# A change to a kernel

A Trainium2 kernel in raw Bass. Each change is traced through the code before it is run; then its result is given, and at the end why.

## The inputs

From the reference program:

~~~python
D_MODEL = 1024
BATCH = 1
SEQ = 256
DEPTH = 2
HEAD_DIM = 64
SB_HEADS = (3 * D_MODEL) // (8 * HEAD_DIM)
FOX_HEADS = (3 * D_MODEL) // (8 * HEAD_DIM)
SB_DIM = SB_HEADS * HEAD_DIM
FOX_DIM = FOX_HEADS * HEAD_DIM
POOL_WINDOWS = (2, 4, 8, 16)
POOL_DIM = D_MODEL // 4
POOL_GROUP = POOL_DIM // len(POOL_WINDOWS)
MIX_DIM = SB_DIM + FOX_DIM + POOL_DIM
SPLIT_POINTS = [SB_DIM, 2 * SB_DIM, 3 * SB_DIM,
                3 * SB_DIM + FOX_DIM, 3 * SB_DIM + 2 * FOX_DIM, 3 * SB_DIM + 3 * FOX_DIM,
                3 * SB_DIM + 3 * FOX_DIM + FOX_HEADS]
C_IN = 3 * SB_DIM + 3 * FOX_DIM + FOX_HEADS + POOL_DIM
Q_BLOCK = 128
MEM_LEN = 256
XA_HEADS = 4
XA_HEAD_DIM = D_MODEL // XA_HEADS
D_FF = ((8 * D_MODEL // 3 + 255) // 256) * 256
N_EXPERTS = 8
TOP_K = 2
MOE_BLOCK = 256
N_DENSE = (DEPTH + 1) // 2
N_MOE = DEPTH // 2
EPS = 1e-6
kernel_name = 'hymba_sb_fox_pool_moe_trunk'
_drawn_inputs = setup_inputs
def setup_inputs(seed: int = 0) -> dict:
    key = jax.random.key(seed)
    ks = jax.random.split(key, 26)
    f32 = jnp.float32
    def nrm(k, shape, fan_in):
        return jax.random.normal(k, shape, f32) * (fan_in ** -0.5)
    def gain(k, shape):
        return 1.0 + 0.05 * jax.random.normal(k, shape, f32)
    return {
        'x': jax.random.normal(ks[0], (BATCH, SEQ, D_MODEL), f32),
        'mem': jax.random.normal(ks[1], (BATCH, MEM_LEN, D_MODEL), f32),
        'mix_norm_pre': gain(ks[2], (DEPTH, D_MODEL)),
        'mix_norm_post': gain(ks[3], (DEPTH, D_MODEL)),
        'w_in': nrm(ks[4], (DEPTH, D_MODEL, C_IN), D_MODEL),
        'b_forget': 2.0 + 0.5 * jax.random.normal(ks[5], (DEPTH, FOX_HEADS), f32),
        'pool_w': nrm(ks[6], (DEPTH, len(POOL_WINDOWS), POOL_GROUP, POOL_GROUP), POOL_GROUP),
        'pool_scale': 1.0 + 0.1 * jax.random.normal(ks[7], (DEPTH, POOL_DIM), f32),
        'w_out': nrm(ks[8], (DEPTH, MIX_DIM, D_MODEL), MIX_DIM),
        'xa_norm_pre': gain(ks[9], (DEPTH, D_MODEL)),
        'xa_norm_post': gain(ks[10], (DEPTH, D_MODEL)),
        'mem_norm': gain(ks[11], (DEPTH, D_MODEL)),
        'xa_wq': nrm(ks[12], (DEPTH, D_MODEL, D_MODEL), D_MODEL),
        'xa_wkv': nrm(ks[13], (DEPTH, D_MODEL, 2 * D_MODEL), D_MODEL),
        'xa_wo': nrm(ks[14], (DEPTH, D_MODEL, D_MODEL), D_MODEL),
        'ffn_norm_pre': gain(ks[15], (DEPTH, D_MODEL)),
        'ffn_norm_post': gain(ks[16], (DEPTH, D_MODEL)),
        'dense_w_gate': nrm(ks[17], (N_DENSE, D_MODEL, D_FF), D_MODEL),
        'dense_w_up': nrm(ks[18], (N_DENSE, D_MODEL, D_FF), D_MODEL),
        'dense_w_down': nrm(ks[19], (N_DENSE, D_FF, D_MODEL), D_FF),
        'router_w': nrm(ks[20], (N_MOE, D_MODEL, N_EXPERTS), D_MODEL),
        'moe_w_gate': nrm(ks[21], (N_MOE, N_EXPERTS, D_MODEL, D_FF), D_MODEL),
        'moe_w_up': nrm(ks[22], (N_MOE, N_EXPERTS, D_MODEL, D_FF), D_MODEL),
        'moe_w_down': nrm(ks[23], (N_MOE, N_EXPERTS, D_FF, D_MODEL), D_FF),
    }
def setup_inputs(seed=0):
    import zlib
    import numpy as np
    out = dict(_drawn_inputs(seed))
    spreads = {}
    factors = {}
    for name, (base, spread) in spreads.items():
        noise = np.random.default_rng([zlib.crc32(name.encode()), seed]).standard_normal(out[name].shape)
        drawn = base * np.exp(spread * noise) if base else spread * noise
        out[name] = __import__('jax').numpy.asarray(drawn.astype(out[name].dtype))
    for name, factor in factors.items():
        out[name] = (out[name] * factor).astype(out[name].dtype)
    return out
~~~

## The kernel

This version passes the check below. Parts that the changes do not touch are left out, as marked.

~~~python
from contextlib import ExitStack, nullcontext
import numpy as np
import concourse.bass as bass
from concourse import mybir
ALU = mybir.AluOpType
ACT = mybir.ActivationFunctionType
AX_X = mybir.AxisListType.X
F32 = mybir.dt.float32
F32R = mybir.dt.float32r
I32 = mybir.dt.int32
U32 = mybir.dt.uint32
P = 128
D = 1024
SEQ = 256
DEPTH = 2
# ... lines 16 to 44 left out
QUARTER = P // 4
# ... lines 46 to 49 left out
GROUPS = 4
# ... lines 51 to 56 left out
MOST = {0: QUARTER, 1: HALF_BLOCK, 2: P, **WIDE_SLOTS}
# ... lines 58 to 83 left out
C_IDENT, C_EPS, C_FIRST = 0, 128, 132
# ... lines 85 to 92 left out
def of_step(s):
    return 2 if s < WIDE_STEPS - 1 else 1
def in_stream():
    order = []
    for u, (_, start, stop) in enumerate(UNITS):
        for s in range(start, stop):
            for kind in ("gate", "up"):
                order += [(u, kind, s, i) for i in range(of_step(s))]
            if s > start:
                order += [(u, "down", s - 1, i) for i in range(of_step(s - 1))]
        order += [(u, "down", stop - 1, i) for i in range(of_step(stop - 1))]
# ... lines 104 to 108 left out
def piece(u, kind, s, i=0):
    return PLACE_OF[u, kind, s, i]
def is_last(u, s):
    return s == UNITS[u][2] - 1
ROWS_AT = {WIDE_STEPS: {(1, "up"): 0, (2, "up"): 1, (3, "up"): 2, (4, "up"): 3, (5, "up"): "spread"},
           WIDE_STEPS // 2: {(0, "up"): 0, (1, "up"): 1, (1, "out"): 2, (2, "up"): 3, (2, "mid"): "spread"}}
def rows_at(u, s, where):
    _, start, stop = UNITS[u]
    what = ROWS_AT[stop - start].get((s - start, where))
    return None if u + 1 == COUNT_UNITS and what != "spread" else what
def lay_out(given):
# ... lines 120 to 133 left out
        at = slice(n * FFC, (n + 1) * FFC)
# ... lines 135 to 137 left out
    for u, (e, start, stop) in enumerate(UNITS):
        for s in range(start, stop):
            n = of_step(s)
            at = slice(s * WIDE, s * WIDE + n * FFC)
            for i in range(n):
                rows = slice(i * (D // n), (i + 1) * (D // n))
                for kind, name in (("gate", "moe_w_gate"), ("up", "moe_w_up")):
                    put(piece(u, kind, s, i), given[name][0, e][rows, at])
                first = s * WIDE + i * FFC
                put(piece(u, "down", s, i), given["moe_w_down"][0, e][first:first + FFC])
# ... lines 148 to 153 left out
def constants():
# ... lines 155 to 161 left out
    for b in (0, SEQ):
        c[:, C_STRICT + b:C_STRICT + b + P] = i < j
        c[:, C_MIN + b:C_MIN + b + P] = np.where(i < j, 0.0, LOW)
        c[:, C_CAUSAL + b:C_CAUSAL + b + P] = np.where(j <= i, 0.0, LOW)
# ... lines 166 to 171 left out
def build(nc, a, out, consts_dram):
    with ExitStack() as ctx:
        def sb(name, shape, dt=F32):
            return ctx.enter_context(nc.sbuf_tensor(name, shape, dt))
        def sem(name):
            return ctx.enter_context(nc.semaphore(name))
        banks = ctx.enter_context(nc.psum_tensor("banks", [P, BANKS, HALF], F32))
# ... lines 179 to 204 left out
        with ExitStack() as as_parts:
            turned_parts = as_parts.enter_context(nc.sbuf_tensor("turned_parts", [P, 2, GROUPS, P], F32R))
# ... lines 207 to 222 left out
        ident = cst[:, C_IDENT:C_IDENT + P]
# ... lines 224 to 269 left out
        place_g = view(after_heads, 3072, TT, SEQ)
# ... lines 271 to 347 left out
        mixed = sem("mixed")
# ... lines 349 to 351 left out
        hidden_turned = sem("hidden_turned")
        hT_half, hT_ready = sem("hT_half"), sem("hT_ready")
        gpre_in, router_ready = sem("gpre_in"), sem("router_ready")
        row_gained, row_high, row_low = sem("row_gained"), sem("row_high"), sem("row_low")
        x_by_dve = sem("x_by_dve")
        rest_silu, rest_hidden, rest_turned, rest_ready = (
            sem(f"rest_{n}") for n in ("silu", "hidden", "turned", "ready"))
        rest_done, half_done = sem("rest_done"), sem("half_done")
# ... lines 360 to 365 stand in the diff
        chosen_ready = sem("chosen_ready")
        rank_full, rank_ready = sem("rank_full"), sem("rank_ready")
        place_ready, place_g_ready = sem("place_ready"), sem("place_g_ready")
        gathered, x_ready = sem("gathered"), sem("x_ready")
        spread_full, spread_ready = sem("spread_full"), sem("spread_ready")
        sum_full, sum_added = sem("sum_full"), sem("sum_added")
# ... lines 372 to 406 left out
        def split_tile(layer, stage, i):
# ... lines 408 to 412 left out
            for j in range(2):
                d = 2 * i + j
                g = GAIN_OF[stage] + KT * layer + d
                high, low = (mix_high, mix_low) if stage == "xaT" else (x_high, x_low)
                parts.append((high[:, d, :], src[:, j * SEQ:(j + 1) * SEQ], gcols[:, g:g + 1], low[:, d, :]))
# ... lines 418 to 442 left out
        def width(s):
            return of_step(s) * FFC
        def blocks_per_step(s):
            return width(s) // P
        def wait_mixed(eng, c):
            eng.wait_ge(mixed, MIXER + (c - c_moe + 1))
        def step_at(e, s):
            return STEPS + step_of(e, s)
        def step_of(e, s):
            return STEPS_BEFORE[e] + s - UNITS[e][1]
        def blocks_of(groups):
            return 1 if groups < 3 else 2
        def turned_of(s):
            return view(banks[:, 7, :], 0, GROUPS, P)[:, 0:2 * of_step(s), :]
        def turned_wide(s):
            both = banks[:, 4:6, :].rearrange("p a b -> p (a b)")
            return view(both, 0, GROUPS, SEQ)[:, 0:2 * of_step(s), :]
        def halves_at(e, s):
            at = 2 if is_last(e, s) else 0
            return range(at, at + of_step(s))
# ... lines 463 to 468 left out
        def experts(eng, name, do):
            for e in range(COUNT_UNITS):
# ... lines 471 to 475 left out
                if here == 0:
                    eng.br_cond(tokens < QUARTER + 1, f"{name}_class0_{e}", f"{name}_over0_{e}")
# ... lines 478 to 485 left out
        def other_classes(eng, name, do):
            for e in range(COUNT_UNITS):
                tokens, here, before = counts[name][e], STRAIGHT.get(e, 1), chosen_in[name][e]
                def choose(label, classes):
# ... lines 490 to 495 left out
                    choose(f"of{rest}", classes[1:])
# ... lines 497 to 515 left out
        def halves_of_output(dst, blocks):
            if blocks == 1:
# ... lines 518 to 533 left out
        def halves(e, kind, s):
            return [(piece(e, kind, s, i), half) for i in range(of_step(s)) for half in range(2)]
# ... lines 536 to 613 left out
        def _(pool):
# ... lines 615 to 630 left out
            for layer in range(DEPTH):
# ... lines 632 to 635 left out
                for h in range(HEADS):
                    at = decay_rows(h, 32)
                    chain(pool.tensor_scalar(fox_q[at, h, :], ones[at, :], ident[at, at.start + h:at.start + h + 1], None,
# ... lines 639 to 661 left out
            last = DEPTH - 1
            pool.wait_ge(xa_mix, XH * DEPTH)
            pool.dma_start(gpre, a["ffn_norm_pre"][last:last + 1, :].to_broadcast([P, D])).then_inc(gpre_in, 16)
            def gated_places(e):
                n = UNITS[e][0]
                pool.wait_ge(spread_full, e)
                for t in range(TT):
                    g = gate[:, t, n:n + 1]
                    for slots in (slice(0, QUARTER), slice(P, SEQ)):
                        pool.tensor_scalar(place_g[:, t, slots], iota[:, slots], rank[:, t, n:n + 1], g, ALU.is_equal, ALU.mult)
                    for i, again in enumerate(rank_again):
                        slots = slice((i + 1) * QUARTER, (i + 2) * QUARTER)
                        ins = pool.tensor_scalar(place_g[:, t, slots], iota[:, slots], again[:, t, n:n + 1], g,
# ... lines 675 to 688 left out
        def _(act):
# ... lines 690 to 694 left out
            def move(out_, in_, scale=1.0):
                return act.activation(out_, in_, ACT.Copy, scale=scale)
# ... lines 697 to 710 left out
            def rms_part(n, t, block, blocks, src):
                width = D // blocks
# ... lines 713 to 718 left out
                if block < blocks - 1:
# ... lines 720 to 812 left out
            def take_hidden(c, r, n, first=False, last=False):
                act.wait_ge(hidden_ready, n + 1)
                if last:
# ... lines 816 to 823 left out
            def step(layer, c, r, n, ahead=(0, 1, 2), last=False):
# ... lines 825 to 829 left out
                if last:
                    take_hidden(c, r, n, last=True)
                split_next(1)
                if not last:
# ... lines 834 to 845 left out
            def dense(layer, c):
# ... lines 847 to 851 left out
                step(layer, c + MIXER - 4, 0, STEPS - 1, last=True)
                act.preload_act_table_set("natural_log_exp_and_others")
                square_output(layer, c + MIXER - 1)
            def take_rows(e, pair, bank):
                act.wait_ge(gathered, ROW_PAIRS * e + pair + 1)
                both = token_rows[:, e % 2, 2 * pair:2 * pair + 2, :].rearrange("p a b -> p (a b)")
                move(both, banks[:, bank, :]).then_inc(x_ready, 1)
            def expert(e, groups):
                blocks, bank = blocks_of(groups), rows_bank(groups)
                def take_silu(s):
                    wait_mixed(act, piece(e, "gate", s, of_step(s) - 1))
                    if groups == 0:
                        used = slice(0, QUARTER * blocks_per_step(s))
                        ins = act.activation(inner[s % 2][used, 0:P], banks[used, 4, 0:P], ACT.Silu)
                    elif groups == 1:
                        ins = act.activation(inner[s % 2][:, 0:width(s) // 2], banks[:, 4, 0:width(s) // 2], ACT.Silu)
                    elif groups < GROUPS:
                        ins = act.activation(inner[s % 2][:, 0:width(s)], banks[:, 4, 0:width(s)], ACT.Silu)
# ... lines 870 to 885 stand in the diff
                    wait_mixed(act, piece(e, "down", last, of_step(last) - 1))
                    move(*halves_of_output(y_sb, blocks)[0]).then_inc(y_first, 1)
                def take_rest(s):
                    act.wait_ge(rest_done, piece(e, "up", s, of_step(s) - 1) - c_moe + 1)
                    used = slice(0, QUARTER * blocks_per_step(s))
                    act.activation(inner_rest[s % 2][used, :], banks[used, 6, 0:P], ACT.Silu).then_inc(rest_silu, 1)
# ... lines 892 to 894 left out
                            wait_mixed(act, c - 2)
                        else:
                            act.wait_ge(half_done, c - 2 - c_moe + 1)
                    if half == 0:
                        wait_loaded(act, c)
                    move(high_half(c, half), raw_half(c, half)).then_inc(half_high, 1)
# ... lines 901 to 906 stand in the diff
                        act.wait_ge(x_ready, len(FIRST_BY_ACT))
                    else:
                        act.wait_ge(x_ready, ROW_PAIRS * (e + 1))
                    move(rows_high[:, :, :], token_rows[:, e % 2, :, 0:P]).then_inc(rows_high_ready, 1)
                    for c, half in halves(e, "gate", start):
                        make_high(c, half)
                    for s in range(start, stop):
                        ups = halves(e, "up", s)
                        downs = halves(e, "down", s - 1) if s > start else []
# ... lines 916 to 919 left out
                        if s > start:
                            take_turned(s - 1)
                        make_high(*ups[-1])
                        for c, half in downs[:-1]:
                            make_high(c, half)
                        next_rows(s, "up")
                        if s > start:
                            make_high(*downs[-1])
                        if s < last:
# ... lines 929 to 939 stand in the diff
                if groups == 3:
                    return split_expert()
                act.nop().then_inc(rest_silu, stop - start)
# ... lines 943 to 948 stand in the diff
                        next_rows(s, where)
                take_output()
            act.preload_act_table_set("natural_log_exp_and_others")
            act.dma_start(gcols[:, :], a["gains"]).then_inc(vectors_in, 16)
            for layer in range(DEPTH):
                pre(layer, 0)
                if layer == 0:
                    split(0, 0)
                    act.wait_ge(vectors_in, 16)
                    act.nop().then_inc(tile_act, 1)
# ... lines 959 to 1032 left out
        def _(dve):
# ... lines 1034 to 1051 left out
            def move(out_, in_, scale=1.0):
                return dve.tensor_scalar(out_, in_, scale, None, ALU.mult)
            def low(out_, in_, high, gain=None):
                if gain is None:
                    return dve.tensor_tensor(out_, in_, plain(high), ALU.subtract)
                return dve.scalar_tensor_tensor(out=out_, in0=in_, scalar=gain, in1=plain(high), op0=ALU.mult,
                                                op1=ALU.subtract)
            def split(layer, c, r=0):
                dve.wait_ge(high_ready, r * RAW + (c + 1))
                low(low_at(c), raw_at(c), high_at(c)).then_inc(low_ready, 1)
            def take(layer, stage, i):
                n = tile(layer, stage, i)
                if splits(layer, stage):
                    dve.wait_ge(tile_high, highs_before(n) + 1)
                    for high, src, gain, dst in split_tile(layer, stage, i):
                        ins = low(dst, src, high, gain)
# ... lines 1068 to 1097 left out
            def decay(layer):
# ... lines 1099 to 1106 left out
                for h in range(HEADS):
                    dve.tensor_scalar(fox_q[decay_rows(h, 0), h, :], fc, ident[0:HEADS, h:h + 1], None, ALU.mult)
# ... lines 1109 to 1131 left out
            def heads(layer):
                for i in range(1, HEADS + 2):
# ... lines 1134 to 1142 left out
                    if i >= 2 and i % 2 == 1:
                        pair = (i - 3) // 2
                        dve.wait_ge(sb_high, PAIRS * layer + pair + 1)
                        low(mix_low[:, pair, :], head_bank(layer, 7)[:, 0:SEQ], mix_high[:, pair, :]).then_inc(sb_mix, 1)
                        dve.wait_ge(fox_high, PAIRS * layer + pair + 1)
                        low(mix_low[:, PAIRS + pair, :], head_bank(layer, 6)[:, 0:SEQ],
# ... lines 1149 to 1162 left out
            def xa_heads(layer):
                for i in range(2, XH + 2):
# ... lines 1165 to 1169 left out
                    low(mix_low[:, both, :].rearrange("p a b -> p (a b)"), cross_bank(layer, 4 + j % 2),
# ... lines 1171 to 1178 left out
            def take_hidden(n, last=False):
                dve.wait_ge(hT_half, n + 1)
                high, dst = hT_last if last else (hT_high, hT_low)
                low(dst, hidden, high).then_inc(hT_ready, 1)
            def step(layer, c, r, n, ahead=(0, 1, 2), last=False):
# ... lines 1184 to 1186 left out
                if not isinstance(n, int) or n:
                    dve.wait_ge(hT_ready, n)
# ... lines 1189 to 1192 left out
                if last:
                    take_hidden(n, True)
                split_next(1)
                if not last:
# ... lines 1197 to 1218 left out
            def dense(layer, c):
# ... lines 1220 to 1224 left out
                step(layer, c + MIXER - 4, 0, STEPS - 1, last=True)
# ... lines 1226 to 1234 left out
            def expert(e, groups):
                blocks = blocks_of(groups)
                def multiply(s):
                    dve.wait_ge(silu_ready, step_at(e, s) + 1)
                    wait_mixed(dve, piece(e, "up", s, of_step(s) - 1))
                    if groups == 0:
                        used = slice(0, QUARTER * blocks_per_step(s))
# ... lines 1242 to 1249 left out
                def take_turned(s):
                    dve.wait_ge(hidden_turned, step_at(e, s) + 1)
                    if groups == 0:
                        ins = move(turned[:, halves_at(e, s)[0], 0:QUARTER * blocks_per_step(s)],
                                   banks[:, 7, 0:QUARTER * blocks_per_step(s)])
                    elif groups == 1:
                        parts = halves_at(e, s)
                        ins = move(turned[:, parts[0]:parts[-1] + 1, 0:P], turned_of(s)[:, 0:len(parts), :])
                    elif groups == 2:
                        ins = move(turned[:, 0:2 * of_step(s), columns_at(e, s)], turned_of(s))
                    elif groups == 3:
                        dve.wait_ge(turned_high, step_of(e, s) + 1)
                        some = slice(0, blocks_per_step(s))
                        ins = low(turned_parts[:, 1, some, :], turned_of(s), turned_parts[:, 0, some, :])
                    else:
                        ins = move(turned[:, 0:2 * of_step(s), :], turned_wide(s))
                    ins.then_inc(hT_ready, 1)
                start, stop = UNITS[e][1:]
                last = stop - 1
                def take_output():
                    wait_mixed(dve, piece(e, "down", last, of_step(last) - 1))
                    move(*halves_of_output(y_sb, blocks)[1]).then_inc(y_second, 1)
                def add_shares(which):
# ... lines 1273 to 1278 stand in the diff
                    rest = inner_rest[s % 2][used, :]
                    dve.tensor_tensor(rest, rest, banks[used, 6, P:2 * P], ALU.mult).then_inc(rest_hidden, 1)
                def take_rest(s):
                    dve.wait_ge(rest_turned, step_of(e, s) + 1)
                    used = slice(0, QUARTER * blocks_per_step(s))
                    move(turned_rest[:, used], banks[:, 6, 2 * P:3 * P][:, used]).then_inc(rest_ready, 1)
                def make_low(c, half):
# ... lines 1286 to 1288 left out
                    low(low_half(c, half), raw_half(c, half), high_half(c, half)).then_inc(half_low, 1)
                def split_expert():
                    dve.wait_ge(rows_high_ready, e + 1)
                    low(rows_low[:, e % 2, :, 0:P], token_rows[:, e % 2, :, 0:P], rows_high[:, :, :]).then_inc(rows_low_ready, 1)
                    for c, half in halves(e, "gate", start):
                        make_low(c, half)
                    for s in range(start, stop):
                        ups = halves(e, "up", s)
                        downs = halves(e, "down", s - 1) if s > start else []
# ... lines 1298 to 1300 left out
                        if s > start:
                            take_turned(s - 1)
# ... lines 1303 to 1307 left out
                            make_low(c, half)
                        multiply(s)
                        if s > start:
                            make_low(*downs[-1])
                        else:
                            add_shares((2, 3))
# ... lines 1314 to 1323 stand in the diff
                if groups == 3:
                    return split_expert()
                dve.nop().then_inc(rest_hidden, stop - start)
# ... lines 1327 to 1332 stand in the diff
                    if s == start:
                        add_shares((0, 1))
                    multiply(s)
                    if s == start:
                        add_shares((2, 3))
                    if groups == GROUPS:
                        take_turned(s)
                if groups < GROUPS:
                    take_turned(last)
                take_output()
            def route_rows():
# ... lines 1344 to 1347 left out
                for t in range(TT):
                    dve.wait_ge(row_high, t + 1)
                    low(xn_low[:, t, :], xn[:, t, :], xn_high[:, t, :]).then_inc(row_low, 1)
                move(strict_one, strict[:, 0:P])
                chain(move(every_one, ones[:, 0:P]))
            def route():
# ... lines 1354 to 1386 left out
                dve.tensor_scalar(up_to_quarter, counted, QUARTER + 0.5, None, ALU.is_lt)
                chain(dve.tensor_scalar(up_to_half, counted, HALF_BLOCK + 0.5, None, ALU.is_lt))
                for t in range(TT):
                    for again, fits, shift in ((rank_again[0], up_to_quarter, QUARTER), (rank_again[1], up_to_half, HALF_BLOCK)):
# ... lines 1391 to 1393 left out
                for t in range(TT):
                    ins = dve.scalar_tensor_tensor(out=rank_again[2][:, t, :], in0=up_to_quarter, scalar=float(QUARTER),
# ... lines 1396 to 1401 left out
            for layer in range(DEPTH):
# ... lines 1403 to 1410 left out
                low(f_low, w_forget[:, layer, :, :], f_high).then_inc(forget_low, 1)
# ... lines 1412 to 1479 left out
        def _(pe):
            def bank(n):
# ... lines 1482 to 1497 left out
            def keep_busy(dst, times):
                for _ in range(times):
                    pe.transpose(dst[:, 0:P], ident, ident)
            def turn_stage(layer, stage, src, ready, count):
                for t in range(TT):
                    pe.wait_ge(ready, count - TT + t + 1)
                    for i in range(COUNT[stage]):
                        n = tile(layer, stage, i)
                        dst = banks[:, n % BANKS, :] if t else bank(n)
                        for j in range(2):
                            ins = pe.transpose(dst[:, j * SEQ + t * P:j * SEQ + (t + 1) * P],
                                               src[:, t, (2 * i + j) * P:(2 * i + j + 1) * P], ident)
                        if t == TT - 1:
                            ins.then_inc(tile_full, 1)
            def pieces(layer, stage, tokens=None, x=x_parts, turned=None, of=None):
                for i in range(COUNT[stage]) if of is None else of:
# ... lines 1514 to 1523 left out
                    dst = bank(n)[:, 0:FFC]
# ... lines 1525 to 1553 left out
            def heads(layer):
                for i in range(1, HEADS + 2):
                    if 2 <= i < HEADS:
                        head_front(layer, i)
                    if i <= HEADS:
# ... lines 1559 to 1569 left out
                        for m in range(3):
                            ins = pe.transpose(head_bank(layer, 5)[:, m * P:(m + 1) * P],
                                               fox_p[:, j % 2, m * P:(m + 1) * P], ident)
# ... lines 1573 to 1575 left out
                    if i >= 2:
                        j, n = i - 2, HEADS * layer + i - 2
                        out_rows, pairs = own_rows(j), PAIRS * layer + j // 2
                        for kind, b, wt, ready, moved, done in ((0, 7, sb_w, sb_wt, sb_mix, sb_out),
                                                                (1, 6, fox_pT, fox_pt, fox_mix, fox_out)):
                            pe.wait_ge(ready, n + 1)
# ... lines 1582 to 1598 left out
            def xa_heads(layer):
                for i in range(1, XH + 2):
# ... lines 1601 to 1604 left out
                    if i <= XH:
# ... lines 1606 to 1609 left out
                        for m in range(TT):
                            for t in range(TT):
                                ins = pe.transpose(cross_bank(layer, 2 + j % 2)[:, m * SEQ + t * P:m * SEQ + (t + 1) * P],
                                                   x_p[:, j % 2, t * SEQ + m * P:t * SEQ + (m + 1) * P], ident)
# ... lines 1614 to 1645 left out
            def down(c, at, n, begin=False, halves=False):
                wait_parts(c)
                pe.wait_ge(hT_ready, n + 1)
# ... lines 1649 to 1659 left out
            def step(c, at, n, begin=False):
                gate_or_up(c, at, 0, before=n)
                gate_or_up(c + 1, (at + 1) % SPLIT, 1, before=n)
                down(c + 2, (at + 2) % SPLIT, n - 1, begin)
            def gather(e, pair, bank):
                pe.wait_ge(place_ready, TT * (e + 1))
                for d in (2 * pair, 2 * pair + 1):
                    for h, part in enumerate((xn_high, xn_low)):
                        for t in range(TT):
                            ins = pe.matmul(banks[:, bank, d % 2 * SEQ:(d % 2 + 1) * SEQ], part[:, t, d * P:(d + 1) * P],
# ... lines 1670 to 1672 left out
            def share(e, halves):
                pe.wait_ge(spread_ready, e + 1)
                pe.wait_ge(y_first, e + 1)
                pe.wait_ge(y_second, e + 1)
                def add(blocks):
                    for i in halves:
                        t, hh = i // 2, i % 2
                        for m in range(blocks):
                            ins = pe.matmul(banks[:, i, :], spread[:, m, t * P:(t + 1) * P],
                                            y_sb[:, m, hh * HALF:(hh + 1) * HALF], start=(m == 0), stop=(m == blocks - 1))
# ... lines 1683 to 1687 left out
            def expert(e, groups):
                blocks, bank = blocks_of(groups), rows_bank(groups)
                x = token_rows[:, e % 2, :, :]
                start, stop = UNITS[e][1:]
                last = stop - 1
                rows_pending = [None]
                def wait_first_rows(i):
                    pe.wait_ge(x_ready, i + 1)
                    pe.wait_ge(x_by_dve, i + 1)
                    if i:
                        pe.nop().then_inc(x_ready, len(FIRST_BY_DVE))
                def plain_product(dst, stay, move, start, stop):
                    return pe.matmul(dst, stay, move, start=start, stop=stop, skip_group_check=True)
                def columns(half, s):
                    kind, dst = ("gate", "up")[half], banks[:, 4 + half, :]
                    per, w = KT // of_step(s), width(s)
                    for i in range(of_step(s)):
                        c = piece(e, kind, s, i)
# ... lines 1706 to 1709 left out
                        for k in range(per):
                            first, last = i == 0 and k == 0, i == of_step(s) - 1 and k == per - 1
                            if groups == 0:
                                for q in range(blocks_per_step(s)):
                                    ins = plain_product(dst[q * QUARTER:(q + 1) * QUARTER, 0:P], x[:, i * per + k, 0:QUARTER],
                                                        wt[:, k, q * P:(q + 1) * P], first, last)
                            elif groups == 1:
                                for h in range(2):
                                    own = slice(h * HALF_BLOCK, (h + 1) * HALF_BLOCK)
                                    ins = plain_product(dst[own, 0:w // 2], x[:, i * per + k, 0:HALF_BLOCK],
                                                        wt[:, k, h * (w // 2):(h + 1) * (w // 2)], first, last)
                            elif groups == 2:
                                ins = plain_product(dst[:, 0:w], x[:, i * per + k, 0:P], wt[:, k, :], first, last)
                            else:
                                for b in range(blocks):
                                    ins = plain_product(banks[:, 4 + 2 * half + b, 0:w], x[:, i * per + k, b * P:(b + 1) * P],
                                                        wt[:, k, :], first, last)
                        ins.then_inc(mixed, 1)
                def rest_columns(half, s):
                    kind, per = ("gate", "up")[half], KT // of_step(s)
                    for i in range(of_step(s)):
                        c = piece(e, kind, s, i)
# ... lines 1732 to 1735 left out
                        for k in range(per):
                            for q in range(blocks_per_step(s)):
                                ins = plain_product(banks[q * QUARTER:(q + 1) * QUARTER, 6, half * P:(half + 1) * P],
                                                    x[:, i * per + k, P:P + QUARTER], wt[:, k, q * P:(q + 1) * P],
                                                    i == 0 and k == 0, i == of_step(s) - 1 and k == per - 1)
# ... lines 1741 to 1743 left out
                def split_columns(which, s):
                    kind, dst = ("gate", "up")[which], banks[:, 4 + which, 0:width(s)]
                    per = KT // of_step(s) // 2
                    at = 0
                    for c, half in halves(e, kind, s):
                        pe.wait_ge(half_low, half_number(c, half) + 1)
                        w_h, w_l = (view(t, 0, per, width(s)) for t in (high_half(c, half), low_half(c, half)))
                        for k in range(per):
                            ins = product(dst, (rows_high[:, at, :], rows_low[:, e % 2, at, 0:P]), (w_h[:, k, :], w_l[:, k, :]),
# ... lines 1753 to 1760 stand in the diff
                        c = piece(e, "down", s, i)
                        for j in range(FPS):
                            pe.wait_ge(half_low, half_number(c, j) + 1)
                            w_h, w_l = high_half(c, j), low_half(c, j)
                            for hh in range(2):
                                half = slice(hh * HALF, (hh + 1) * HALF)
                                ins = product(banks[:, hh, :], [turned_parts[:, n, 2 * i + j, :] for n in range(2)],
                                              (w_h[:, half], w_l[:, half]), s == start and i == 0 and j == 0, True)
                            count_half(ins, j)
                def turn(s):
                    pe.wait_ge(hidden_ready, step_at(e, s) + 1)
                    if groups == GROUPS:
                        for b in range(blocks):
                            for j in range(blocks_per_step(s)):
                                ins = pe.transpose(turned_wide(s)[:, j, b * P:(b + 1) * P], inner_wide[:, b, j * P:(j + 1) * P],
                                                   ident)
                    else:
                        for j in range((1, of_step(s))[groups] if groups < 2 else blocks_per_step(s)):
                            ins = pe.transpose(turned_of(s)[:, j, :], inner[s % 2][:, j * P:(j + 1) * P], ident)
                    ins.then_inc(hidden_turned, 1)
                def turn_rest(s):
                    pe.wait_ge(rest_hidden, step_of(e, s) + 1)
                    pe.transpose(banks[:, 6, 2 * P:3 * P], inner_rest[s % 2], ident).then_inc(rest_turned, 1)
                def outputs(s, of=None):
                    pe.wait_ge(hT_ready, step_at(e, s) + 1)
                    if e and s == start:
                        pe.wait_ge(sum_added, 4 * e)
                    for i in range(of_step(s)) if of is None else of:
                        c = piece(e, "down", s, i)
# ... lines 1790 to 1792 left out
                        for hh in range(2):
                            half = slice(hh * HALF, (hh + 1) * HALF)
                            if groups == 1:
                                for j in range(FPS):
                                    own = slice(j * HALF_BLOCK, (j + 1) * HALF_BLOCK)
                                    at = halves_at(e, s)
                                    if of_step(s) == 2:
# ... lines 1800 to 1802 left out
                                    ins = plain_product(banks[own, hh, :], stay, wt[:, j, half], first, True)
                            elif groups == 2:
                                for j in range(FPS):
                                    ins = plain_product(banks[:, hh, :], turned[:, 2 * i + j, columns_at(e, s)], wt[:, j, half],
                                                        first and j == 0, True)
                            else:
                                for b in range(blocks):
                                    for j in range(FPS):
                                        ins = plain_product(banks[:, 2 * b + hh, :], turned[:, 2 * i + j, b * P:(b + 1) * P],
                                                            wt[:, j, half], first and j == 0, True)
                        ins.then_inc(mixed, 1)
                def quarter_outputs(s, of=range(2)):
                    pe.wait_ge(hT_ready, step_at(e, s) + 1)
                    if e and s == start:
                        pe.wait_ge(sum_added, 4 * e)
                    for hh in of:
                        for q in range(blocks_per_step(s)):
                            if hh == 0 and q % 2 == 0:
                                wait_loaded(pe, piece(e, "down", s, q // 2))
                            own = slice(q * QUARTER, (q + 1) * QUARTER)
                            wt = view(raw_at(piece(e, "down", s, q // 2)), 0, FPS, D)
                            ins = plain_product(banks[own, hh, :], turned[:, halves_at(e, s)[0], own],
# ... lines 1825 to 1827 left out
                def rest_outputs(s):
                    pe.wait_ge(rest_ready, step_of(e, s) + 1)
                    if e and s == start:
                        pe.wait_ge(sum_added, 4 * e)
                    for i in range(of_step(s)):
                        wait_loaded(pe, piece(e, "down", s, i))
                    for hh in range(2):
                        for q in range(blocks_per_step(s)):
                            own = slice(q * QUARTER, (q + 1) * QUARTER)
                            wt = view(raw_at(piece(e, "down", s, q // 2)), 0, FPS, D)
                            ins = plain_product(banks[own, 2 + hh, :], turned_rest[:, own],
# ... lines 1839 to 1855 stand in the diff
                    if what == "spread":
                        pe.wait_ge(spread_ready, e + 1)
                    elif what is not None:
                        pe.wait_ge(x_ready, ROW_PAIRS * (e + 1) + what + 1)
                def next_rows(s, where):
                    what = rows_at(e, s, where)
                    if what is None:
                        return
# ... lines 1864 to 1870 stand in the diff
                    for s in range(start, stop):
                        if s == start + 1:
                            ahead = pe.mark_branch_hint_location()
                        pe.wait_ge(hT_ready, step_at(e, s))
                        columns(0, s)
                        if e and s == start:
# ... lines 1877 to 1881 left out
                        turn(s)
                        for where in ("up", "out", "mid"):
                            next_rows(s, where)
                    outputs(last)
                    wait_rows_taken()
                    return ahead
                def split_expert():
                    for s in range(start, stop):
                        if s == start + (stop - start) // 2:
                            ahead = pe.mark_branch_hint_location()
                        if s > start:
                            pe.wait_ge(rest_ready, step_of(e, s))
# ... lines 1894 to 1899 left out
                        pe.wait_ge(silu_ready, step_at(e, s))
                        split_columns(0, s)
                        if s > start:
                            wait_rows_taken()
                            turn(s - 1)
                        elif e:
                            share(e - 1, (0, 1))
                        turn_rest(s)
                        split_columns(1, s)
                        if s > start:
                            pe.wait_ge(hT_ready, step_at(e, s - 1) + 1)
                        elif e:
                            share(e - 1, (2, 3))
# ... lines 1913 to 1927 stand in the diff
                if groups == 3:
                    return split_expert()
                pe.nop().then_inc(rest_turned, stop - start)
                pe.nop().then_inc(rest_done, PIECES_BEFORE[e + 1] - PIECES_BEFORE[e])
                pe.nop().then_inc(half_done, PIECES_BEFORE[e + 1] - PIECES_BEFORE[e])
                if groups == GROUPS:
                    return serial_expert()
                which = quarter_outputs if groups == 0 else outputs
                for s in range(start, stop):
                    if s == start + (stop - start) // 2:
                        ahead = pe.mark_branch_hint_location()
                    pe.wait_ge(silu_ready, step_at(e, s))
# ... lines 1940 to 1942 left out
                    if s > start:
                        wait_rows_taken()
                        turn(s - 1)
# ... lines 1946 to 1948 left out
                    if s > start:
                        pe.wait_ge(hT_ready, step_at(e, s - 1) + 1)
                    next_rows(s, "up")
                    if s == last:
                        which(s - 1, range(1))
                        next_rows(s, "mid")
                        wait_rows_taken()
                        turn(s)
# ... lines 1957 to 1960 left out
                which(last)
                return ahead
            pe.wait_ge(ident_in, 16)
            pe.nop().then_inc(tile_full, 1)
            keep_busy(banks[:, 0, :], AT_START)
            for layer in range(DEPTH):
                turn_stage(layer, "mixT", xn, xn_ready, TT * (3 * layer + 1))
                if layer == 0:
                    keep_busy(bank(tile(layer, "u")), BEHIND_TURN)
                pieces(layer, "u", turned="mixT")
                dst = bank(tile(layer, "f"))
# ... lines 1972 to 1982 left out
                for c in range(COUNT["pool"]):
                    pe.matmul(bank(tile(layer, "pool", c))[:, 0:SEQ], poolw[:, layer, c, :], pool_r[:, c, :],
                              start=True, stop=True).then_inc(tile_full, 1)
                pieces(layer, "v", x_parts, of=range(4))
# ... lines 1987 to 1990 left out
                pieces(layer, "v", x_parts, of=range(4, COUNT["v"]))
# ... lines 1992 to 1996 left out
                pieces(layer, "xq", x=mix_parts, of=range(6))
# ... lines 1998 to 2000 left out
                pieces(layer, "xq", x=mix_parts, of=range(6, COUNT["xq"]))
                xa_heads(layer)
                pieces(layer, "xo", mix_parts)
                keep_busy(bank(tile(layer, "ffT")), BEHIND_XO)
                turn_stage(layer, "ffT", xn, xn_ready, TT * (3 * layer + 3))
                c = first_piece(layer) + PIECES
                if layer == 0:
# ... lines 2008 to 2012 left out
                    down(c + MIXER - 1, 2, STEPS - 1, halves=True)
                    pe.nop().then_inc(hidden_turned, STEPS)
# ... lines 2015 to 2062 left out
~~~

## The check

Each version is built for the chip and then run in the instruction-level simulator with its race detector on. The run must end, and the outputs must be finite and agree with the reference within bounds. A version can fail by a data race, a semaphore race, a deadlock, NaN or inf, wrong values, a read of memory that it has not written, or a refusal by the build. The simulator fills memory that was never written with NaN and refuses most reads of bytes that still belong to an earlier tile. The race detector takes semaphore waits and drains, with what follows from them, as order. Queue order serves between TensorE's matmuls and transposes, except in the row-tile case below; on another engine it does not order a compute instruction's write after an earlier compute instruction's read, whatever the distance. It also counts as data races, when nothing orders them, two engines on one PSUM bank and 32-partition quadrant, reads included; two matmuls from different row tiles of one tiling mode into one bank and quadrant; and two Pool instructions in which different Q7 cores both read or both write the same 16 partitions, the cores being counted from each operand's start partition. A wait on an engine's compute instruction covers its earlier compute instructions. Most reads of SBUF or PSUM bytes last written under another tensor's name are refused, padding included.

## Change 1, to the kernel above

~~~diff
--- before.py
+++ after.py
@@ -360,6 +360,7 @@
         half_high, half_low = sem("half_high"), sem("half_low")
         rows_high_ready, rows_low_ready = sem("rows_high_ready"), sem("rows_low_ready")
         turned_high = sem("turned_high")
+        first_high, first_turned = sem("first_high"), sem("first_turned")
         y_first, y_second = sem("y_first"), sem("y_second")
         logits_full = sem("logits_full")
         gap_ready, gap_exp = sem("gap_ready"), sem("gap_exp")
@@ -870,16 +871,16 @@
                     else:
                         ins = act.activation(inner_wide[:, :, 0:width(s)], banks[:, 4:6, 0:width(s)], ACT.Silu)
                     ins.then_inc(silu_ready, 1)
-                def take_spread():
+                def take_spread(at):
                     act.wait_ge(spread_full, e + 1)
                     move(spread[:, 0:blocks, :].rearrange("p a b -> p (a b)"),
-                         banks[:, bank, 0:blocks * SEQ]).then_inc(spread_ready, 1)
+                         banks[:, at, 0:blocks * SEQ]).then_inc(spread_ready, 1)
                 start, stop = UNITS[e][1:]
                 last = stop - 1
                 def next_rows(s, where):
                     what = rows_at(e, s, where)
                     if what == "spread":
-                        take_spread()
+                        take_spread(5 if groups == 3 and where == "mid" else bank)
                     elif what is not None:
                         take_rows(e + 1, what, bank)
                 def take_output():
@@ -901,6 +902,17 @@
                 def take_turned(s):
                     act.wait_ge(hidden_turned, step_at(e, s) + 1)
                     move(turned_parts[:, 0, 0:blocks_per_step(s), :], turned_of(s)).then_inc(turned_high, 1)
+                def take_last_turned():
+                    act.wait_ge(hidden_turned, step_at(e, last) + 1)
+                    if of_step(last) == 2:
+                        move(turned_parts[:, 0, 0:2, :], turned_of(last)[:, 0:2, :]).then_inc(first_high, 1)
+                    else:
+                        move(turned_parts[:, 0, 0:2, :], turned_of(last)).then_inc(turned_high, 1)
+                        act.nop().then_inc(first_high, 1)
+                def take_rest_turned():
+                    act.wait_ge(first_turned, e + 1)
+                    wait_mixed(act, piece(e, "down", last - 1, 1))
+                    move(turned_parts[:, 0, 2:4, :], turned_of(last)[:, 2:4, :]).then_inc(turned_high, 1)
                 def split_expert():
                     if e == 0:
                         act.wait_ge(x_by_dve, len(FIRST_BY_DVE))
@@ -929,11 +941,13 @@
                             for c, half in halves(e, "gate", s + 1):
                                 make_high(c, half)
                         next_rows(s, "out")
+                    take_last_turned()
                     next_rows(last, "mid")
                     downs = halves(e, "down", last)
                     for c, half in downs[:2]:
                         make_high(c, half)
-                    take_turned(last)
+                    if of_step(last) == 2:
+                        take_rest_turned()
                     for c, half in downs[2:]:
                         make_high(c, half)
                     take_output()
@@ -943,6 +957,7 @@
                 act.nop().then_inc(turned_high, stop - start)
                 act.nop().then_inc(half_high, 2 * (PIECES_BEFORE[e + 1] - PIECES_BEFORE[e]))
                 act.nop().then_inc(rows_high_ready, 1)
+                act.nop().then_inc(first_high, 1)
                 for s in range(start, stop):
                     take_silu(s)
                     for where in ("up", "out", "mid"):
@@ -1273,6 +1288,17 @@
                     if e:
                         for i in which:
                             add_share(e - 1, i)
+                def take_last_turned():
+                    if of_step(last) == 2:
+                        dve.wait_ge(first_high, e + 1)
+                        low(turned_parts[:, 1, 0:2, :], turned_of(last)[:, 0:2, :],
+                            turned_parts[:, 0, 0:2, :]).then_inc(first_turned, 1)
+                    else:
+                        take_turned(last)
+                        dve.nop().then_inc(first_turned, 1)
+                def take_rest_turned():
+                    dve.wait_ge(turned_high, step_of(e, last) + 1)
+                    low(turned_parts[:, 1, 2:4, :], turned_of(last)[:, 2:4, :], turned_parts[:, 0, 2:4, :]).then_inc(hT_ready, 1)
                 def multiply_rest(s):
                     dve.wait_ge(rest_silu, step_of(e, s) + 1)
                     used = slice(0, QUARTER * blocks_per_step(s))
@@ -1314,10 +1340,12 @@
                         if s < last:
                             for c, half in halves(e, "gate", s + 1):
                                 make_low(c, half)
+                    take_last_turned()
                     downs = halves(e, "down", last)
                     for c, half in downs[:2]:
                         make_low(c, half)
-                    take_turned(last)
+                    if of_step(last) == 2:
+                        take_rest_turned()
                     for c, half in downs[2:]:
                         make_low(c, half)
                     take_output()
@@ -1327,6 +1355,7 @@
                 dve.nop().then_inc(rest_ready, stop - start)
                 dve.nop().then_inc(half_low, 2 * (PIECES_BEFORE[e + 1] - PIECES_BEFORE[e]))
                 dve.nop().then_inc(rows_low_ready, 1)
+                dve.nop().then_inc(first_turned, 1)
                 for s in range(start, stop):
                     if s > start and groups < GROUPS:
                         take_turned(s - 1)
@@ -1753,8 +1782,9 @@
                                           at == 0, at == KT - 1)
                             at += 1
                         count_half(ins, half)
-                def split_outputs(s, of=None):
-                    pe.wait_ge(hT_ready, step_at(e, s) + 1)
+                def split_outputs(s, of=None, ready=True):
+                    if ready:
+                        pe.wait_ge(hT_ready, step_at(e, s) + 1)
                     if e and s == start:
                         pe.wait_ge(sum_added, 4 * e)
                     for i in range(of_step(s)) if of is None else of:
@@ -1839,17 +1869,17 @@
                                                 wt[:, q % 2, hh * HALF:(hh + 1) * HALF], s == start, True)
                             if hh and q % 2:
                                 ins.then_inc(rest_done, 1)
-                def scatter():
+                def scatter(at_bank):
                     pe.wait_ge(place_g_ready, TT * (e + 1))
                     for m in range(blocks):
                         for t in range(TT):
                             at = slice(m * SEQ + t * P, m * SEQ + (t + 1) * P)
                             if groups == 3 and m:
                                 for q in range(4):
-                                    ins = plain_product(banks[q * QUARTER:(q + 1) * QUARTER, bank, at],
+                                    ins = plain_product(banks[q * QUARTER:(q + 1) * QUARTER, at_bank, at],
                                                         place_g[:, t, P:P + QUARTER], ident, True, True)
                             else:
-                                ins = pe.transpose(banks[:, bank, at], place_g[:, t, m * P:(m + 1) * P], ident)
+                                ins = pe.transpose(banks[:, at_bank, at], place_g[:, t, m * P:(m + 1) * P], ident)
                     ins.then_inc(spread_full, 1)
                 def wait_rows_taken():
                     what, rows_pending[0] = rows_pending[0], None
@@ -1864,7 +1894,7 @@
                     wait_rows_taken()
                     rows_pending[0] = what
                     if what == "spread":
-                        scatter()
+                        scatter(5 if groups == 3 and where == "mid" else bank)
                     else:
                         gather(e + 1, what, bank)
                 def serial_expert():
@@ -1913,15 +1943,21 @@
                         next_rows(s, "up")
                         if s == last:
                             split_outputs(s - 1, range(1))
+                            wait_rows_taken()
+                            turn(s)
                             next_rows(s, "mid")
                             rest_outputs(s)
                             split_outputs(s - 1, range(1, 2))
-                            wait_rows_taken()
-                            turn(s)
                         elif s > start:
                             split_outputs(s - 1)
                             next_rows(s, "out")
-                    split_outputs(last)
+                    if of_step(last) == 2:
+                        pe.wait_ge(first_turned, e + 1)
+                        split_outputs(last, range(1), False)
+                        split_outputs(last, range(1, 2))
+                    else:
+                        split_outputs(last)
+                    wait_rows_taken()
                     return ahead
                 if e:
                     pe.wait_ge(x_ready, ROW_PAIRS * (e + 1))
~~~

### Trace

1. Hunks in order.
 - Semaphores `first_high` and `first_turned` are added.
 - ACT `take_spread(at)`: reads bank 5 for `groups == 3 and where == "mid"`, else `bank`.
 - ACT `take_last_turned` and `take_rest_turned`: halves 0:2 and 2:4 of `turned_parts[:, 0]`, from bank 7.
 - ACT tail order: last turned, "mid", two down halves, rest turned, remaining halves. One `first_high` nop for other classes.
 - DVE: the same two parts into `turned_parts[:, 1]`; tail order; a `first_turned` nop.
 - PE `split_outputs(..., ready=True)` can skip the `hT_ready` wait.
 - PE `scatter(at_bank)`: bank 5 or `bank`.
 - PE tail: `wait_rows_taken(); turn(s)` move ahead of "mid"; outputs of the last step are split; a closing `wait_rows_taken()`.

2. Sizes. `D_FF` is 2816. The layout fits FFC = 256, so `WIDE_STEPS` = 6 with five steps of 512 and one of 256. A unit is 6 steps or 3 steps. A unit ending at step 5 has `of_step(last)` = 1; a unit ending at step 2 has 2. In a 3-step unit "spread" is at (2,"mid"); in a 6-step unit it is at (5,"up"), where the bank stays `bank`. The values of `UNITS` and `rows_bank` are left out. The waits around turning suggest the rows bank shares bank 7 with `turned_of`.

3. Do the two sides pick the same scatter bank? PE uses `scatter(5 if groups == 3 and where == "mid" else bank)` and ACT uses the identical expression. `rows_at` has the same arguments on both. They match in every class.

4. Is bank 5 free when the scatter writes it? Its last writer is `split_columns(1, last)`, read by DVE `multiply(last)`. PE now runs `turn(s)` first, whose first line is `pe.wait_ge(hidden_ready, step_at(e, s) + 1)`, a count that DVE's multiply supplies. So DVE's read has finished before the scatter. ACT's `take_silu` reads bank 4 and does not touch bank 5. The scatter's products start fresh. Clear on entry.

5. Who touches bank 5 while ACT reads it? After the scatter PE does `rest_outputs` (banks 2, 3) and `split_outputs` (banks 0, 1). The next bank 5 write is in the next unit. The closing `wait_rows_taken()` makes PE wait `spread_ready >= e + 1`, which ACT's move increments. Without that line there would be a collision; with it the order holds, for the final unit too, since "spread" survives in `rows_at`.

6. Bank 7. Before `turn(last)`, `wait_rows_taken()` closes pending row pair 3 (3-step) or the spread (6-step). The earlier turned tile was read by ACT and then DVE, and PE waited `hT_ready` for step last-1. Then for `of_step` 2 the readers alternate: ACT move 0:2 gives `first_high`; DVE waits it and reads 0:2, giving `first_turned`; ACT waits that before reading 2:4, giving `turned_high`; DVE waits that. The Trainium skill's PSUM page counts two engines reading one bank and quadrant as a collision, reads included; these four waits leave no overlap. PE's next write to bank 7 comes after `split_outputs(last, range(1, 2))`, which waits `hT_ready` for the last step.

7. `turned_parts` reuse. ACT overwrites [0, 0:2] while PE may still be reading the previous step's half? `split_outputs(last-1, range(1))` reads indices 0, 1 and precedes `turn(last)`; ACT waits `hidden_turned` of that turn, which covers earlier PE instructions. Indices 2, 3 are read by `split_outputs(last-1, range(1, 2))`, after the turn, so ACT needs another wait: `wait_mixed(act, piece(e, "down", last - 1, 1))`. This piece is counted when that product ends. DVE's [1, 0:2] and [1, 2:4] writes inherit both orders through `first_high` and `turned_high`. DVE's earlier read of part 0 at last-1 is ordered through `hT_ready`, then PE, then `hidden_turned`. For `of_step` 1 only indices 0:2 are written, which the turn covers.

8. New PE reads. `split_outputs(last, range(1), False)` reads parts 0 and 1 at indices 0, 1 after `first_turned >= e + 1`; DVE's low follows ACT's move. Indices 2, 3 are read after `hT_ready`, which only `take_rest_turned` increments on this path, once per step. `turned_high` also rises once for the last step. Both totals match the old ones.

9. Counts of the new semaphores. Each unit adds one to each: split with two pieces (one engine instruction), split with one piece (a nop), other classes (a nop before the step loop). Could a nop of the next unit satisfy a wait early? DVE reaches unit e+1 only past `take_output`, which waits on PE's last piece, and PE counted that after its `first_turned` wait. ACT increments `first_high` again only after waiting for `first_turned`, or in a path that nobody waits on. No increment can overtake a waiter.

10. Deadlock, 3-step unit, last = start+2. PE now needs `multiply(last)` before `split_outputs(last-1, 1)` and `rest_outputs(last)`. DVE, before `multiply(last)`, makes three lows of down(last-1), needing ACT's highs; these wait on pieces c-2, which are gate or up pieces of the last step, already issued by PE ahead of the turn. Silu needs the gate product, also earlier. `rest_outputs(last)` needs `rest_ready`; DVE's tail holds no `take_rest`, so it lies in the loop, ahead of the tail. The loader's release lines are left out.

11. The tail. ACT: `hidden_turned` (PE turn), `spread_full` (PE scatter, next), highs of down(last, 0), whose c-2 is down(last-1, 0), done before the turn. Then `first_turned` from DVE, which waited only `first_high`; then down(last-1, 1), which PE reaches after `rest_outputs`. PE's `first_turned` and `half_low` for piece 0 come from DVE's first two items. The second half follows `turned_high`. ACT's highs for down(last, 1) need c-2 = down(last-1, 1), already waited. No cycle appears. With one piece, DVE's `take_turned(last)` waits a `turned_high` that ACT gives before its down halves; this also ends.

12. Operands: ACT and DVE read fp32 PSUM and write SBUF, with slices within [P, 4, P]; DVE takes one PSUM input. In the calls for `last` the `e and s == start` path is not hit since last differs from start. All new names are bound before use.

13. Weighing. The riskiest accesses are the scatter into bank 5 and ACT's write of parts 2:4. The first is closed by `turn`'s `hidden_ready` wait and the final `wait_rows_taken()`, the second by `wait_mixed(... last - 1, 1)`. No fault was reached, with a residue in the unseen loader lines. The forecast is a pass.

Verdict before the run: it passes the check (chance of passing: 84 in 100).

### Result

The version passed the check. It also gave the right result on a Trainium2 chip.

## Why change 1 passed

A near version failed with a data race:

~~~text
PsumBankConflict: PSUM bank conflict (core 0): Activation READ(banks) and the earlier DVE READ(banks) both use PSUM bank 7, partitions 0-31, and nothing orders them: the earlier instruction is DVE instruction #648 and engine Activation is only synchronized with DVE instructions through #647.
Prior Instruction I-6316 : DVE TensorTensor wait:S[first_high]>=2 out=[dt.float32r@turned_parts_set+512:[[1024, 128], [1, 256]]] in=[dt.float32@banks_set+3584:[[4096, 128], [1, 256]], dt.float32@turned_parts_set:[[1024, 128], [1, 256]]] op=AluOpType.subtract  update:S[first_turned]++1
[cut]
~~~

From that version to this one:

~~~diff
--- before.py
+++ after.py
@@ -911,4 +911,5 @@
                         act.nop().then_inc(first_high, 1)
                 def take_rest_turned():
+                    act.wait_ge(first_turned, e + 1)
                     wait_mixed(act, piece(e, "down", last - 1, 1))
                     move(turned_parts[:, 0, 2:4, :], turned_of(last)[:, 2:4, :]).then_inc(turned_high, 1)
~~~

The tightest place is bank 7 in the last step of a split unit with `of_step(last) == 2`. One turned tile is now read in four parts by two engines: ACT 0:2, DVE 0:2, ACT 2:4, DVE 2:4. Each part needs the previous reader to have finished, even where the columns differ.

The line that keeps it right is `act.wait_ge(first_turned, e + 1)` in `take_rest_turned`. DVE raises `first_turned` when its `low` of halves 0:2 ends, so ACT's second read cannot overlap it.

The near version lacks only that line. Its message names DVE I-6316, the subtract that waits `first_high` and updates `first_turned`, and an Activation read of bank 7, partitions 0-31. ACT was synchronized with DVE only through #647, one instruction short of #648. The remaining `wait_mixed(act, piece(e, "down", last - 1, 1))` orders ACT after a PE product of the previous step, which does not require DVE's first-part read.

The rule comes from the message, and the PSUM skill page says the same: two engines on one bank and quadrant collide, reads against reads included. Harm on a chip from the near version: not run.

The trace in hindsight. The forecast was right, and step 6 decided it: it lists the four reads of bank 7 and the wait between each pair, including `first_turned` before ACT's 2:4 read. The near version's message confirms that this wait is needed.

Step 5 is false where it says that without the closing `wait_rows_taken()` there would be a collision. With two pieces, ACT's bank 5 move comes before its `turned_high` move in `take_rest_turned`, DVE waits for that `turned_high` before it raises `hT_ready`, and PE waits for that `hT_ready` in `split_outputs(last, range(1, 2))`, so PE is already ordered after the bank 5 read. Step 13 repeats that credit. Step 6 also miscounts: it speaks of four waits, but it lists three between the four reads, on `first_high`, `first_turned` and `turned_high`. Neither slip changes the forecast.

Step 2 rests on left-out lines for FFC, `WIDE_STEPS`, `UNITS` and the rows bank; step 10 rests on the loop place of DVE's `take_rest` and on the loader. The pass settles in the simulator the doubts about deadlock in the reordered tail and about the bank 5 scatter. Step 13 ranked bank 5 and the write of parts 2:4 as riskiest, while the near version failed at the bank 7 reads that step 6 had closed.

To carry over. When a PSUM tile's evacuation by two engines is split into parts, check a wait between every consecutive pair of reads by different engines in the same bank and quadrant, both directions, even where the columns differ and nothing is written.
